# A change to a kernel

A Trainium2 kernel in Tile. Each change is traced through the code before it is run; then its result is given, and at the end why.

## The inputs

From the reference program:

~~~python
D_MODEL = 1024
BATCH = 1
SEQ = 512
DEPTH = 1
N_POOL_GROUPS = 4
POOL_GROUP_DIM = 128
POOL_WIDTH = N_POOL_GROUPS * POOL_GROUP_DIM
POOL_WINDOWS = (2, 4, 8, 16)
ATT_HEADS = 4
ATT_QK_DIM = 64
ATT_V_DIM = 2 * ATT_QK_DIM
ATT_QK_WIDTH = ATT_HEADS * 2 * ATT_QK_DIM
ATT_WIDTH = ATT_HEADS * ATT_V_DIM
Q_BLOCK = 128
REC_HEADS = 4
REC_K_DIM = 128
REC_V_DIM = 128
REC_K_WIDTH = REC_HEADS * REC_K_DIM
REC_WIDTH = REC_HEADS * REC_V_DIM
REC_CHUNK = 64
N_BRANCHES = 3
FFN_HIDDEN = ((math.ceil(8 * D_MODEL / 3) + 255) // 256) * 256
NORM_EPS = 1e-6
IN_SIZES = (
    POOL_WIDTH,
    ATT_QK_WIDTH, ATT_QK_WIDTH, ATT_WIDTH,
    REC_K_WIDTH, REC_K_WIDTH, REC_K_WIDTH,
    REC_WIDTH, REC_WIDTH,
    N_BRANCHES * D_MODEL,
)
IN_COLS = (POOL_WIDTH + 2 * ATT_QK_WIDTH + ATT_WIDTH + 3 * REC_K_WIDTH
           + 2 * REC_WIDTH + N_BRANCHES * D_MODEL)
kernel_name = "hybrid_pool_diffattn_hgrn2_encoder"
_drawn_inputs = setup_inputs
def setup_inputs(seed: int = 0) -> dict:
    key = jax.random.key(seed)
    ks = jax.random.split(key, 21)
    f32 = jnp.float32
    nrm = lambda k, shape: jax.random.normal(k, shape, f32)
    return {
        "x": nrm(ks[0], (BATCH, SEQ, D_MODEL)),
        "norm1_g": 1.0 + 0.02 * nrm(ks[1], (DEPTH, D_MODEL)),
        "w_in": nrm(ks[2], (DEPTH, D_MODEL, IN_COLS)) * D_MODEL ** -0.5,
        "pool_w": nrm(ks[3], (DEPTH, N_POOL_GROUPS, POOL_GROUP_DIM, POOL_GROUP_DIM)) * POOL_GROUP_DIM ** -0.5,
        "pool_scale": 1.0 + 0.1 * nrm(ks[4], (DEPTH, POOL_WIDTH)),
        "lam_q1": 0.1 * nrm(ks[5], (DEPTH, ATT_QK_DIM)),
        "lam_k1": 0.1 * nrm(ks[6], (DEPTH, ATT_QK_DIM)),
        "lam_q2": 0.1 * nrm(ks[7], (DEPTH, ATT_QK_DIM)),
        "lam_k2": 0.1 * nrm(ks[8], (DEPTH, ATT_QK_DIM)),
        "diff_norm_g": 1.0 + 0.02 * nrm(ks[9], (DEPTH, ATT_V_DIM)),
        "hgrn_lb": 0.5 * nrm(ks[10], (2, DEPTH, REC_K_WIDTH)),
        "hgrn_norm_g": 1.0 + 0.02 * nrm(ks[11], (DEPTH, REC_V_DIM)),
        "w_up_pool": nrm(ks[12], (DEPTH, POOL_WIDTH, D_MODEL)) * POOL_WIDTH ** -0.5,
        "w_up_attn": nrm(ks[13], (DEPTH, ATT_WIDTH, D_MODEL)) * ATT_WIDTH ** -0.5,
        "w_up_rec": nrm(ks[14], (DEPTH, REC_WIDTH, D_MODEL)) * REC_WIDTH ** -0.5,
        "w_out": nrm(ks[15], (DEPTH, D_MODEL, D_MODEL)) * D_MODEL ** -0.5,
        "norm2_g": 1.0 + 0.02 * nrm(ks[16], (DEPTH, D_MODEL)),
        "w_ffn_in": nrm(ks[17], (DEPTH, D_MODEL, 2 * FFN_HIDDEN)) * D_MODEL ** -0.5,
        "w_ffn_out": nrm(ks[18], (DEPTH, FFN_HIDDEN, D_MODEL)) * FFN_HIDDEN ** -0.5,
        "final_norm_g": 1.0 + 0.02 * nrm(ks[19], (D_MODEL,)),
    }
def setup_inputs(seed=0):
    import zlib
    import numpy as np
    out = dict(_drawn_inputs(seed))
    spreads = {}
    factors = {'lam_q1': 64.0,
     'lam_k2': 3.634,
     'diff_norm_g': 6.507,
     'hgrn_norm_g': 22.987,
     'norm2_g': 4.542,
     'final_norm_g': 8.061,
     'pool_scale': 3.42}
    for name, (base, spread) in spreads.items():
        noise = np.random.default_rng([zlib.crc32(name.encode()), seed]).standard_normal(out[name].shape)
        drawn = base * np.exp(spread * noise) if base else spread * noise
        out[name] = __import__('jax').numpy.asarray(drawn.astype(out[name].dtype))
    for name, factor in factors.items():
        out[name] = (out[name] * factor).astype(out[name].dtype)
    return out
~~~

## The kernel

This version passes the check below. Parts that the changes do not touch are left out, as marked.

~~~python
from contextlib import ExitStack, contextmanager
from itertools import islice
import numpy as np
import concourse.bass as bass
import concourse.tile as tile
from concourse import mybir
from concourse.masks import make_identity
from concourse._compat import with_exitstack
F32 = mybir.dt.float32
F32R = mybir.dt.float32r
U8 = mybir.dt.uint8
AF = mybir.ActivationFunctionType
ALU = mybir.AluOpType
PSUM = bass.MemoryType.PSUM
P = 128
S = 512
D = 1024
NB = S // P
# ... lines 19 to 24 left out
LEVELS = (1, 2, 4, 8, 16, 32, 64)
OFF = {n: 512 * i for i, n in enumerate(("u", "aq", "ak", "av", "rq", "rf", "rb", "ri", "rg"))}
GATE0 = 9 * 512
def strided(t, offset, dims):
    return bass.AP(tensor=t.tensor, offset=t.offset + offset, ap=[list(t.ap[0])] + [list(d) for d in dims])
class Pipe:
# ... lines 31 to 33 left out
    def mark(self, name):
        self.events[name] = self.t
    def run(self, streams):
        live = [[g, 0.0, None] for g in streams]
        while live:
            for s in live:
                if s[2] is not None and s[2][1] in self.events:
                    s[1] = max(s[1], self.events[s[2][1]] + s[2][2])
                    s[2] = None
            free = [s for s in live if s[2] is None]
            assert free, [s[2] for s in live]
            s = next((s for s in free if s[1] <= self.t), None)
            if s is None:
# ... lines 47 to 50 left out
            except StopIteration:
                live = [o for o in live if o is not s]
                continue
            s[1] = self.t
            if y is not None and y[0] == "w":
                s[1] = self.t + y[1]
            elif y is not None:
                s[2] = y
@with_exitstack
def encoder_kernel(ctx: ExitStack, tc: tile.TileContext, x, norm1_g, w_in, pool_w, pool_scale,
# ... lines 61 to 65 left out
    mark = pipe.mark
    def pool(name, bufs=1, **kw):
        return tc.tile_pool(name=name, bufs=bufs, **kw)
    def mm(out_, lhsT, rhs, start, stop, chain=False):
        i = nc.tensor.matmul(out_, lhsT=lhsT, rhs=rhs, start=start, stop=stop, skip_group_check=chain)
        tc.keep_in_program_order(i)
        n = 1
        for d in rhs.shape[1:]:
            n *= d
        pipe.t += max(0.107, n * 0.0004167 + 0.002) if rhs.dtype == F32R else max(0.216, n * 0.001667 + 0.004)
    def transpose(out_, in_, idn):
        tc.keep_in_program_order(nc.tensor.transpose(out_, in_, idn))
        pipe.t += 0.108
    def pad(where, nbytes, name):
        where.tile([P, nbytes // 4], F32, name=name, bufs=1)
    pad(ctx.enter_context(pool("top", side="right")), 192, "top")
    const = ctx.enter_context(pool("const"))
    wraw = ctx.enter_context(pool("wraw", 2))
    wsp = ctx.enter_context(pool("wsp", 3))
    small = ctx.enter_context(pool("small", 5))
    psum = ctx.enter_context(pool("psum", 3, space=PSUM))
    def bank(name, shape=(P, 512)):
        return psum.tile(list(shape), F32, name=name, bufs=2 if name == "tp" else 3)
# ... lines 89 to 93 left out
    ident = const.tile([P, P], F32, name="ident")
    make_identity(nc, ident)
# ... lines 96 to 99 left out
    masks = const.tile([P, len(LEVELS), P], U8, name="masks")
# ... lines 101 to 109 left out
    def rsqrt_eps(dst, mean):
        ms = small.tile([P, 8], F32, name="ms")[:, :mean.shape[1]]
        eng = nc.vector if mean.space == PSUM else nc.gpsimd
        eng.tensor_scalar(out=ms, in0=mean, scalar1=1.0, scalar2=EPS, op0=ALU.mult, op1=ALU.add)
        return pow_mhalf(dst, ms)
    LAST, FF = {}, {}
    class Chunk:
        def __init__(self, src, a, b, where=None):
            self.src, self.a, self.b, self.raw, self.left, self.where = src, a, b, None, 0, where
        def ready(self):
            return self.where is None or self.where in LAST
        def load(self):
            self.raw = (LAST[self.where] if self.where else wraw).tile([P, self.a, self.b], F32, name="raw")
# ... lines 123 to 132 left out
    def split_w(view, a, b, wpool=None, skip=0):
# ... lines 134 to 136 left out
        nc.scalar.copy(out=hi, in_=view)
        LAST["wlo"] = nc.vector.tensor_tensor(out=lo, in0=view, in1=hi.bitcast(F32), op=ALU.subtract).ins
        return hi, lo
    class Jobs:
# ... lines 141 to 153 left out
        def pump(self, need=()):
            while True:
                live = [c for c in self.chunks[:self.c] if c.left and not c.where]
                if self.c < len(self.chunks) and len(live) < 2 and self.chunks[self.c].ready():
# ... lines 158 to 160 left out
                    continue
                if self.p < len(self.parts):
                    p = self.parts[self.p]
                    if p.ready() and p.chunk.raw is not None and (p in need or p.wpool or self.held < self.limit):
# ... lines 165 to 167 left out
                        continue
# ... lines 169 to 178 left out
    class PairChunk:
# ... lines 180 to 182 left out
        def ready(self):
            return self.where is None or self.where in LAST
        def load(self):
            self.raw = (LAST[self.where] if self.where else wraw).tile([P, 2, KT, P], F32, name="raw")
# ... lines 187 to 190 left out
        def add(self):
            half = KT // 2 * P
            sums = self.sums = LAST["ws"].tile([P, 4, half], F32, name="sums", bufs=1)
            w11, w12 = strided(self.raw, 0, [[1, half]]), strided(self.raw, half, [[1, half]])
            nc.vector.tensor_tensor(out=strided(sums, 0, [[2 * half, 2], [1, half]]),
                                    in0=strided(self.raw, 0, [[3 * half, 2], [1, half]]),
                                    in1=strided(self.raw, 2 * half, [[0, 2], [1, half]]), op=ALU.add)
# ... lines 198 to 200 left out
    def behind(after):
        with ExitStack() as st:
            for i in after:
                st.enter_context(tc.issue_after(i))
            yield
    class PairPart:
# ... lines 207 to 210 left out
        def ready(self):
            after = self.chunk.after[self.which]
            return (after is None or after in FF) and (self.which in (0, 3) or "ws" in LAST)
# ... lines 214 to 217 left out
        def sums_and_split(self):
            k = KT // 2
            if self.which in (1, 2):
                if self.chunk.sums is None:
# ... lines 222 to 224 left out
                nc.scalar.copy(out=hi, in_=view)
# ... lines 226 to 236 left out
    def pair_parts(name, src1, src2, after=(None,) * 4, skip=0):
        ch = PairChunk(src1, src2)
        ch.name = name
        ch.after = after
        return [PairPart(ch, i, skip) for i in range(4)]
    def product(ps, part, n, r, start):
        terms = [(part.hi, r[0]), (part.hi, r[1]), (part.lo, r[0])]
        for i, (w, m) in enumerate(terms):
            for k in range(KT // 2):
                mm(ps, w[:, n, k, :], m[:, k, :], start and i == 0 and k == 0,
# ... lines 247 to 249 left out
    class Forms:
# ... lines 251 to 255 left out
        def make(self, pool_, full, v):
# ... lines 257 to 263 left out
            order = ("d", "n2", "n1", "n4")
# ... lines 265 to 268 left out
            def done(i):
                on_act = nc.scalar.copy(out=hi[:, i], in_=v[i]).ins
                setattr(self, order[i], (hi[:, i], lo[:, i]))
# ... lines 272 to 275 left out
            dve(stt, out=v[1], in0=v[0], scalar=-1.0, in1=f["r11"], op0=ALU.mult, op1=ALU.subtract)
# ... lines 277 to 279 left out
            dve(stt, out=v[3], in0=v[1], scalar=-1.0, in1=f["r21"], op0=ALU.mult, op1=ALU.subtract)
            done(0)
            FF["forms_end"] = done(3)
    class SplitForms(Forms):
        def make(self, pool_, work):
# ... lines 285 to 293 left out
            stt(out=v[:, 1], in0=v[:, 0], scalar=-1.0, in1=v[:, 1], op0=ALU.mult, op1=ALU.subtract)
            stt(out=v[:, 3], in0=v[:, 1], scalar=-1.0, in1=v[:, 3], op0=ALU.mult, op1=ALU.subtract)
            for i, n in ((1, "n2"), (2, "n1"), (0, "d"), (3, "n4")):
                nc.scalar.copy(out=hi[:, i], in_=v[:, i])
# ... lines 298 to 315 left out
    def quarter_parts(w, c0, n, where=None, skip=0):
        v = w.rearrange("(kt p) c -> p kt c", p=P)
        for c in range(0, n, 256):
            ch = Chunk(v[:, :, c0 + c:c0 + c + 256], KT, 256, where if c == 0 else None)
            yield slice(c, c + 256), [Part(ch, lambda raw, j=j: raw[:, j:j + 4, :], 4, 256, None, skip)
                                       for j in (0, 4)]
    def cols_mm(ps, part, r, nk, sub=0, lo_col=0, n=512, r_lo_last=False):
        c = slice(lo_col, lo_col + n)
        ws = slice(sub * P, sub * P + P)
# ... lines 325 to 327 left out
        for i, (w, m) in enumerate(terms):
            for k in range(nk):
                mm(ps[:, c], w[:, k, ws], m[:, k, c], i == 0 and k == 0, i == 2 and k == nk - 1)
                if k % 2:
                    yield
    def rows_mm(ps, a, bs, parts, per, ks=range(KT)):
        terms = [(a[0], "hi"), (a[1], "hi"), (a[0], "lo")]
        for i, (l, j) in enumerate(terms):
            for k in ks:
                mm(ps, l[:, k, bs], getattr(parts[k // per], j)[:, k % per, :],
# ... lines 338 to 340 left out
    def norm_rows(src, g_b, work, after=None):
        sq = work.tile([P, D], F32, name="hrow")
        ss = small.tile([P, 1], F32, name="ss")
        with tc.issue_after(after) if after is not None else ExitStack():
# ... lines 345 to 348 left out
        for half in range(2):
            cs = slice(half * 512, half * 512 + 512)
            on_dve = nc.vector.scalar_tensor_tensor(out=h[:, cs], in0=src[:, cs], scalar=rstd, in1=g_b[:, cs],
                                                    op0=ALU.mult, op1=ALU.mult).ins
        return h, on_dve, on_act
    def rows_T(h, hT, b, half, after=None, where="tp", full=None):
        hi, lo = hT
        pt = bank(where, (P, 4, P))
        for j in range(4):
            c = half * 4 + j
            transpose(pt[:, j, :], h[:, c * P:(c + 1) * P], ident)
        ks = slice(half * 4, half * 4 + 4)
        bs = slice(b * P, (b + 1) * P)
        on_act = nc.scalar.copy(out=hi[:, ks, bs], in_=pt).ins
        if full is not None:
            nc.scalar.copy(out=full[:, ks, bs], in_=pt)
        with tc.issue_after(after) if after is not None else ExitStack():
            LAST["hT_lo"] = nc.vector.tensor_tensor(out=lo[:, ks, bs], in0=pt, in1=hi[:, ks, bs].bitcast(F32),
# ... lines 367 to 388 left out
    held = None
    for b in range(NB):
# ... lines 391 to 393 left out
        with tc.issue_after(held) if held is not None else ExitStack():
# ... lines 395 to 409 left out
    maskf = xg.tile([P, len(LEVELS), P], F32, name="maskf")
    nc.sync.dma_start(out=maskf, in_=c_masks)
    def busy(n):
        ps = bank("mm")
        for _ in range(n):
            mm(ps[:, 0:P], ident, ident, True, True)
    busy(6)
    gt = bank("tp")
    transpose(gt[:, 0:KT], g_rows, ident[0:KT, 0:KT])
# ... lines 419 to 421 left out
    for half in range(2):
        gt = bank("rc", (P, 4, P))
        for j in range(4):
            transpose(gt[:, j, :], g_cols[:, half * 4 + j:half * 4 + j + 1].to_broadcast([P, P]), ident)
# ... lines 426 to 430 left out
    def first_split(after, lo_after=None):
        f = First()
        with behind((after,) if lo_after is None else (after, lo_after)):
# ... lines 434 to 437 left out
    for b in range(2):
        where = ("tp", "rc")[b]
        after = h01[1][1] if b == 0 else LAST["wlo"]
# ... lines 441 to 447 left out
    jobs.held = 3
    def small_vectors():
        vt = bank("tp")
        transpose(vt[:, 0:14], vecs, ident[0:14, 0:14])
        nc.vector.tensor_copy(out=vcol, in_=vt[:, 0:14])
        nc.vector.tensor_scalar(out=gain_a, in0=vcol[:, 12:13], scalar1=1.0 - (0.8 - 0.6), scalar2=None, op0=ALU.mult)
# ... lines 454 to 459 left out
        nc.vector.tensor_tensor(out=sm, in0=sm, in1=rs, op=ALU.mult)
        nc.vector.tensor_tensor(out=lb, in0=sm, in1=sm, op=ALU.subtract)
        nc.vector.tensor_scalar(out=om, in0=lb, scalar1=-1.0, scalar2=1.0, op0=ALU.mult, op1=ALU.add)
        lsum = xg.tile([P, 2], F32, name="lsum")
        ltmp = xg.tile([P, 64], F32, name="ltmp")
        for i in range(2):
            nc.vector.tensor_tensor_reduce(out=ltmp, in0=lam4[:, 2 * i, :], in1=lam4[:, 2 * i + 1, :], scale=1.0,
                                           scalar=0.0, op0=ALU.mult, op1=ALU.add, accum_out=lsum[:, i:i + 1])
# ... lines 468 to 470 left out
    ps0 = [bank("mm") for _ in range(3)]
# ... lines 472 to 477 left out
    with tc.issue_after(LAST["hT_lo"]):
        small_vectors()
        nc.vector.tensor_copy(out=masks, in_=maskf)
    st0.close()
    def head_norm(o_ps, tmp, gain, r0=None, bufs=2):
        og = tmp.tile([P, S], F32, name="og", bufs=bufs)
        sq = tmp.tile([P, S], F32, name="sqo", bufs=bufs)
# ... lines 485 to 487 left out
        sp = bank("tp")
        for b in range(NB):
            mm(sp[:, b:b + 1], sq[:, b * P:(b + 1) * P], onesD, True, True)
        r = small.tile([P, NB], F32, name="rso")
        if r0 is None:
            rsqrt_eps(r, sp[:, 0:NB])
        else:
            m = small.tile([P, NB], F32, name="mo")
            nc.vector.tensor_tensor(out=m, in0=sp[:, 0:NB], in1=r0, op=ALU.mult)
            nc.vector.tensor_tensor(out=m, in0=m, in1=r0, op=ALU.mult)
            nc.vector.tensor_scalar(out=m, in0=m, scalar1=EPS, scalar2=None, op0=ALU.add)
            pow_mhalf(r, m)
            nc.vector.tensor_tensor(out=r, in0=r, in1=r0, op=ALU.mult)
        yield ("w", 3.55)
        rb = bank("tp")
        for b in range(NB):
            transpose(rb[:, b * P:(b + 1) * P], r[:, b:b + 1].to_broadcast([P, P]), ident)
# ... lines 505 to 509 left out
    def gate_job(idx, dt):
        def body(part):
            ps = bank("mm")
# ... lines 513 to 517 left out
    def gate_pair_bodies(idx, dt):
# ... lines 519 to 521 left out
        def first(part):
            f = LAST["gforms"]
            c["x"], c["zy"] = bank("mm")[:, 0:256], bank("rc")
# ... lines 525 to 527 left out
            nc.scalar.copy(out=c["a"][:, 0:256], in_=c["x"])
            yield from product(c["zy"][:, 0:256], part, 1, f.r21, True)
        def second(part):
# ... lines 531 to 533 left out
            nc.scalar.copy(out=c["a"][:, 256:], in_=c["x"])
            yield from product(c["y"], part, 0, f.n1, True)
            FF["y1"] = (nc.scalar.copy(out=c["b"][:, 256:], in_=c["y"]).ins,)
        def third(part):
            f = LAST["gforms"]
            yield from product(c["x"], part, 0, f.d, False)
            nc.vector.tensor_tensor(out=c["b"][:, 256:], in0=c["x"], in1=c["b"][:, 256:], op=ALU.add)
            yield from product(c["y"], part, 1, f.r22, False)
            nc.vector.tensor_tensor(out=c["a"], in0=c["a"], in1=c["zy"], op=ALU.add)
        def fourth(part):
            sigmoid(c["b"][:, 256:], c["b"][:, 256:], -1.0)
            sigmoid(c["a"], c["a"])
            yield from product(c["x"], part, 0, LAST["gforms"].n4, False)
            sigmoid(c["b"][:, 0:256], c["x"], -1.0)
        return first, second, third, fourth
    def up_job(idx, dt, y, first, last_hl):
        def body(part):
            ps = bank("mm")
            yield from cols_mm(ps, part, y(), 4, dt % 2)
            sg = gate_sb.pop((idx, dt))
            if first:
                nc.vector.tensor_tensor(out=merged[:, dt, :], in0=ps, in1=sg, op=ALU.mult)
                return
            nc.vector.tensor_tensor(out=sg, in0=ps, in1=sg, op=ALU.mult)
            nc.vector.tensor_tensor(out=merged[:, dt, :], in0=merged[:, dt, :], in1=sg, op=ALU.add)
            if last_hl:
                hi, lo = last_hl()
                nc.scalar.copy(out=hi[:, dt, :], in_=merged[:, dt, :])
                nc.vector.tensor_tensor(out=lo[:, dt, :], in0=merged[:, dt, :],
                                        in1=hi[:, dt, :].bitcast(F32), op=ALU.subtract)
        return body
    class Branch:
        def __init__(self, idx, y, w_up, first=False, last_hl=None):
            self.idx, self.y, self.first, self.last_hl = idx, y, first, last_hl
            self.gates = col_parts(w_in2, KT, GATE0 + idx * D, D)
            self.ups = col_parts(w_up[0], 4, 0, D)
        def add_gates(self, dts):
            for dt in dts:
                jobs.add([next(self.gates)], gate_job(self.idx, dt))
        def add_gate_pairs(self, dts):
            for dt in dts:
                c0 = GATE0 + self.idx * D + dt * P
                parts = pair_parts(f"gate{self.idx}{dt}", *(w_cols[:, :, c:c + P] for c in (c0, c0 + P)), skip=64)
                for part, body in zip(parts, gate_pair_bodies(self.idx, dt)):
                    jobs.add([part], body)
        def add_ups(self, dts, skips=()):
            for dt in dts:
                if dt % 2 == 0:
                    self.part = next(self.ups)
                    self.part.skip = 64 if dt in skips else 0
                body = up_job(self.idx, dt, self.y, self.first, self.last_hl)
                jobs.add([self.part], body)
    fronts, sgs = {}, {}
    y_rec = new_y(yr)
    stR = ExitStack()
    rv = stR.enter_context(pool("rv"))
    rh = stR.enter_context(pool("rh", 2))
    rt = stR.enter_context(pool("rt", 2))
    v_rec = rv.tile([P, NB, 512], F32, name="v_rec")
    def front_tiles(h):
        fronts[h] = (rh.tile([P, 4, S], F32, name="kq", bufs=3),
                     rh.tile([P, 2, S], F32, name="f", bufs=3), rh.tile([P, S], F32, name="q", bufs=3))
    def front_evac(h, i, ps):
        kq, f, q = fronts[h]
        if i == 0:
            nc.scalar.activation(out=q, in_=ps, func=AF.Copy, scale=float(P) ** -0.5)
            return
        d = i - 1
        key = kq[:, 2 + d, :]
        nc.scalar.activation(out=f[:, d, :], in_=ps, func=AF.Sigmoid)
        nc.scalar.activation(out=key, in_=ps, func=AF.Sigmoid, scale=-1.0)
        j = d * 4 + h
        nc.vector.tensor_scalar(out=f[:, d, :], in0=f[:, d, :], scalar1=om[:, j:j + 1],
                                scalar2=lb[:, j:j + 1], op0=ALU.mult, op1=ALU.add)
        nc.vector.tensor_scalar(out=key, in0=key, scalar1=om[:, j:j + 1], scalar2=None, op0=ALU.mult)
    def first_front_job():
        front_tiles(0)
        for i in range(3):
            yield from cols_mm(ps0[i], first[i], hT, KT, 0, 256, 256)
            front_evac(0, i, ps0[i])
        mark("F0")
    def front_job(h, i):
# ... lines 616 to 622 stand in the diff
            front_evac(h, i, ps)
            if i == 2:
                mark(f"F{h}")
        return body
    def values_job(cs, evac, last):
        def body(*parts):
            for b in range(NB):
                ps = bank("mm")[:, 0:256]
                yield from rows_mm(ps, hT, slice(b * P, (b + 1) * P), parts, 4)
                evac(b, cs, ps)
            if last:
                mark(last)
        return body
    def v_rec_evac(b, cs, ps):
        nc.scalar.copy(out=v_rec[:, b, cs], in_=ps)
    def rec_gate_job(h):
        def body(part):
            ps = bank("mm")
            yield from cols_mm(ps, part, hT, KT)
            sg = rh.tile([P, S], F32, name="sg", bufs=3)
            nc.scalar.activation(out=sg, in_=ps, func=AF.Sigmoid)
            nc.vector.tensor_tensor(out=sg, in0=ps, in1=sg, op=ALU.mult)
            sgs[h] = sg
            mark(f"G{h}")
        return body
    def rec_scan(h):
        if h:
            yield ("e", f"S{h - 1}", 0.5)
        yield ("e", f"F{h}", 3.8)
# ... lines 652 to 658 stand in the diff
        def key_copy(n):
            kc = rh.tile([P, S], F32, name="kc", bufs=3)
            nc.scalar.copy(out=strided(kc, 0, [[2 * n, S // (2 * n)], [n, 2], [1, n]]),
# ... lines 662 to 687 stand in the diff
            nc.vector.tensor_tensor(out=xv, in0=xv, in1=tv, op=ALU.mult)
            if n < 64:
                kc = key_copy(2 * n)
            for off, o in ((0, tstep + 1), (S + n, 0)):
# ... lines 692 to 725 stand in the diff
        nc.vector.tensor_tensor(out=og, in0=og, in1=rbp, op=ALU.mult)
        nc.scalar.copy(out=y_rec[0][:, h, :], in_=og)
        nc.vector.tensor_tensor(out=y_rec[1][:, h, :], in0=og, in1=y_rec[0][:, h, :].bitcast(F32), op=ALU.subtract)
    cols = {n: col_parts(w_in2, KT, OFF[n] + P, 512 - P, P) for n in ("rq", "rf", "rb")}
    cols["rg"] = col_parts(w_in2, KT, OFF["rg"], 512, P)
    vparts = list(quarter_parts(w_in2, OFF["ri"], 512, None, 192))
    def add_front(h):
        for i, n in enumerate(("rq", "rf", "rb")):
            jobs.add([next(cols[n])], front_job(h, i))
    def add_rec_gate(h):
        jobs.add([next(cols["rg"])], rec_gate_job(h))
    br_rec = Branch(2, lambda: y_rec, w_up_rec, first=True)
    jobs.jobs.append((first, lambda *_: first_front_job()))
    add_front(1)
    add_front(2)
    add_rec_gate(0)
    for i, (cs, parts) in enumerate(vparts):
        jobs.add(parts, values_job(cs, v_rec_evac, "V" if i else None))
    add_rec_gate(1)
    add_front(3)
    add_rec_gate(2)
    add_rec_gate(3)
    br_rec.add_gates(range(4))
    n_rec = len(jobs.jobs)
    att = {}
    ATT = {}
    def att_front_job(h, what):
        top, bot = slice(0, 64), slice(64, 128)
        def body(part):
            if what == "aq":
                if h >= 2:
                    yield ("e", f"QK{h - 2}", 0.0)
                att[h] = {n: ATT["ah"].tile([P, S], F32R, name=n) for n in ("q0", "q1", "k0", "k1", "l0", "l1")}
            t = att[h]
            ps = bank("mm")
            yield from cols_mm(ps, part, hT, KT)
            if what == "aq":
                for n, own, other in (("q0", top, bot), ("q1", bot, top)):
                    nc.scalar.activation(out=t[n][own, :], in_=ps[own, :], func=AF.Copy, scale=-0.125)
                    nc.vector.scalar_tensor_tensor(out=t[n][other, :], in0=ps[own, :], scalar=-0.125,
                                                   in1=t[n][own, :].bitcast(F32), op0=ALU.mult, op1=ALU.subtract)
                return
            for n, l, own, other in (("k0", "l0", top, bot), ("k1", "l1", bot, top)):
                nc.scalar.copy(out=t[n][own, :], in_=ps[own, :])
                nc.scalar.copy(out=t[n][other, :], in_=ps[own, :])
                for rows in (own, other):
                    nc.vector.tensor_tensor(out=t[l][rows, :], in0=ps[own, :], in1=t[n][own, :].bitcast(F32),
                                            op=ALU.subtract)
            mark(f"AF{h}")
        return body
    def v_att_evac(b, cs, ps):
        vh, vl = ATT["v"]
        nc.scalar.copy(out=vh[:, b, cs], in_=ps)
        nc.vector.tensor_tensor(out=vl[:, b, cs], in0=ps, in1=vh[:, b, cs].bitcast(F32), op=ALU.subtract)
    def att_head(h):
        if h:
            yield ("e", f"T{h - 1}", 0.0)
        yield ("e", f"AF{h}", 4.4)
        t = att.pop(h)
        at, (vh, vl), aT, y_attn = ATT["at"], ATT["v"], ATT["aT"], ATT["y"]
        strip = ATT["strip"].tile([P, 896], F32, name="strip")
        nc.sync.dma_start(out=strip, in_=c_dist[h])
        zz = at.tile([P, NB, 2], F32, name="zz")
        rr = at.tile([P, NB, 2], F32, name="rr")
        probs = {}
        def scores(i):
            bs = slice(i * P, (i + 1) * P)
            mx = small.tile([P, 2], F32, name="mx")
            ex = []
            for c in range(2):
                ps = bank("rc")
                mm(ps, t[f"q{c}"][:, bs], t[f"k{c}"], True, False)
                mm(ps, t[f"q{c}"][:, bs], t[f"l{c}"], False, True)
                s = at.tile([P, S], F32, name=f"s{c}")
                nc.vector.tensor_tensor_reduce(out=s, in0=strip[:, 384 - P * i:896 - P * i], in1=ps, scale=1.0,
                                               scalar=3.0e38, op0=ALU.add, op1=ALU.min, accum_out=mx[:, c:c + 1])
                nc.scalar.activation(out=s, in_=s, func=AF.Exp, scale=-1.0, bias=mx[:, c:c + 1],
                                     accum_out=zz[:, i, c:c + 1])
                ex.append(s)
            nc.vector.reciprocal(out=rr[:, i, :], in_=zz[:, i, :])
            co = small.tile([P, 1], F32, name="co")
            nc.vector.scalar_tensor_tensor(out=co, in0=zz[:, i, 0:1], scalar=nlam, in1=rr[:, i, 1:2],
                                           op0=ALU.mult, op1=ALU.mult)
            nc.vector.scalar_tensor_tensor(out=ex[0], in0=ex[1], scalar=co, in1=ex[0], op0=ALU.mult, op1=ALU.add)
            probs[i] = ex[0]
        def turn(i):
            bs = slice(i * P, (i + 1) * P)
            p = probs.pop(i)
            pt = bank("tp", (P, NB, P))
            for k in range(NB):
                transpose(pt[:, k, :], p[:, k * P:(k + 1) * P], ident)
            nc.scalar.copy(out=aT[0][:, :, bs], in_=pt)
            nc.vector.tensor_tensor(out=aT[1][:, :, bs], in0=pt, in1=aT[0][:, :, bs].bitcast(F32), op=ALU.subtract)
        scores(0)
        for i in range(NB):
            yield ("w", 2.5)
            if i + 1 < NB:
                scores(i + 1)
            else:
                mark(f"QK{h}")
# ... lines 826 to 829 left out
        mark(f"T{h}")
        yield ("e", "VA", 1.5)
        yield ("w", 1.5)
        ps = bank("rc")
        es = slice(h * P, (h + 1) * P)
        terms = [(vh, aT[0]), (vl, aT[0]), (vh, aT[1])]
        for i, (a, r) in enumerate(terms):
            for k in range(NB):
                mm(ps, a[:, k, es], r[:, k, :], i == 0 and k == 0, i == 2 and k == NB - 1)
            yield
        mark(f"PV{h}")
        og, rbp = yield from head_norm(ps, at, gain_a, rr[:, :, 0], 1)
        nc.vector.tensor_tensor(out=og, in0=og, in1=rbp, op=ALU.mult)
        nc.scalar.copy(out=y_attn[0][:, h, :], in_=og)
# ... lines 844 to 860 left out
    POOL = {}
    PAD = 16
    def pool_job(g, win):
        def body(part):
            pt2, rc = POOL["t"], POOL["rc"]
            ps = bank("mm")
# ... lines 867 to 870 left out
            nc.scalar.copy(out=u[:, PAD:PAD + S], in_=ps)
            cur, lo_t, hi_t = u, -PAD, S + PAD
            m = 1
            while m < win:
# ... lines 875 to 883 left out
            nc.vector.tensor_tensor(out=d, in0=cur[:, PAD:PAD + S], in1=rc[:, g, :], op=ALU.mult)
            nc.vector.tensor_tensor(out=d, in0=d, in1=u[:, PAD:PAD + S], op=ALU.subtract)
            hi, lo = (pt2.tile([P, S], F32R, name=n) for n in ("dhi", "dlo"))
            nc.scalar.copy(out=hi, in_=d)
            nc.vector.tensor_tensor(out=lo, in0=d, in1=hi.bitcast(F32), op=ALU.subtract)
            POOL[g] = hi, lo
            mark(f"U{g}")
        return body
    def pool_mix():
        whi, wlo = POOL["wp"]
        nc.scalar.copy(out=whi, in_=POOL["w"])
        nc.vector.tensor_tensor(out=wlo, in0=POOL["w"], in1=whi.bitcast(F32), op=ALU.subtract)
        for g in range(4):
            yield ("e", f"U{g}", 9.3)
            ps = bank("rc")
            hi, lo = POOL.pop(g)
            for i, (w, r) in enumerate(((whi, hi), (whi, lo), (wlo, hi))):
                mm(ps, w[:, g, :], r, i == 0, i == 2)
            y = POOL["y"]
            nc.scalar.activation(out=y[0][:, g, :], in_=ps, func=AF.Copy, scale=pscale[:, g:g + 1])
            nc.vector.scalar_tensor_tensor(out=y[1][:, g, :], in0=ps, scalar=pscale[:, g:g + 1],
                                           in1=y[0][:, g, :].bitcast(F32), op0=ALU.mult, op1=ALU.subtract)
        mark("M")
# ... lines 907 to 926 left out
    def out_quarter_job(cs, first):
        def body(*parts):
            m, x2 = LAST["m"], LAST["x2"]
            pss = {}
            for b in range(3 if first else 0):
                pss[b] = bank("mm")[:, 0:256]
                yield from rows_mm(pss[b], m, slice(b * P, (b + 1) * P), parts, 4, range(KT - 2))
            for b in range(NB):
                ps = pss.get(b)
                if ps is None:
                    ps = bank("mm")[:, 0:256]
                yield from rows_mm(ps, m, slice(b * P, (b + 1) * P), parts, 4, range(KT - 2 if b in pss else 0, KT))
                nc.vector.tensor_tensor(out=x2[:, b, cs], in0=x2[:, b, cs], in1=ps, op=ALU.add)
        return body
    def out_last_job():
        def body(*parts):
            for b in range(NB):
                ps = bank("mm")
                yield from rows_mm(ps, LAST["m"], slice(b * P, (b + 1) * P), parts, 2)
# ... lines 946 to 948 left out
                mark(f"N{b}")
        return body
    def norm2_stream():
        for b in range(NB):
# ... lines 953 to 957 left out
            mark(f"H{b}")
# ... lines 959 to 961 left out
        def tile(self, *a, **k):
            return LAST["wp"].tile(*a, **k)
# ... lines 964 to 966 left out
    def ffn_pair_evac(j, pg, pu):
        sl = FF["t"].tile([P, S], F32, name="silu")
        nc.scalar.activation(out=sl, in_=pg, func=AF.Silu)
        nc.vector.tensor_tensor(out=hid_of(j), in0=pu, in1=sl, op=ALU.mult)
# ... lines 971 to 973 left out
    def ffn_start_job(p1, u0, g0):
        yield ("e", "H1", 1.3)
        yield from pair_bodies[1][0](p1)
        FF["first"] = [bank("mm"), bank("rc")]
# ... lines 978 to 993 left out
    def ffn_pair_bodies(j):
        c = {}
        def first(part):
            f = FF["forms"]
            c["x"], c["zy"] = bank("mm")[:, 0:256], bank("rc")
            c["u"] = FF["t"].tile([P, S], F32, name="u")
            yield from product(c["x"], part, 0, f.r11, True)
            nc.scalar.copy(out=c["u"][:, 0:256], in_=c["x"])
            yield from product(c["zy"][:, 0:256], part, 1, f.r21, True)
            if j == 4:
                w = part.hi.rearrange("p n k c -> p (n k c)")
                for skip in (0, 16):
                    mm(bank("tp"), w[:, 0:P], w[:, skip:skip + 512], True, True)
        def second(part):
# ... lines 1008 to 1014 left out
            nc.scalar.copy(out=c["u"][:, 256:], in_=c["x"])
            yield from product(y, part, 0, f.n1, True)
            FF["y1"] = (nc.scalar.copy(out=c["g"], in_=y).ins,)
# ... lines 1018 to 1030 left out
        def fourth(part):
# ... lines 1032 to 1034 left out
            nc.vector.tensor_tensor(out=hid_of(j), in0=c["sl"], in1=c["u"], op=ALU.mult)
# ... lines 1036 to 1040 left out
    after = {1: (None, None, "forms_mid", "forms_mid"), 2: ("g1",) * 4, 3: ("s12_2",) * 4}
# ... lines 1042 to 1057 left out
    def hid_split(i):
# ... lines 1059 to 1063 left out
        nc.scalar.copy(out=hi, in_=view)
# ... lines 1065 to 1071 left out
    def out_sums(b, c0, w, col, out_=None):
# ... lines 1073 to 1077 left out
        nc.vector.tensor_tensor(out=x if out_ is None else out_, in0=x, in1=FF["g"][:, c0:c0 + w], op=ALU.mult)
        return sq
    def out_eps(b):
        s = FF["stats"][:, 4 * b:4 * b + 1]
        nc.vector.tensor_scalar(out=s, in0=s, scalar1=1.0, scalar2=EPS, op0=ALU.mult, op1=ALU.add)
    def out_rstd(b, n):
        st = [FF["stats"][:, 4 * b + i:4 * b + i + 1] for i in range(n)]
        ms = small.tile([P, 1], F32, name="ss2")
        if n == 2:
            on_dve = nc.vector.tensor_tensor(out=ms, in0=st[0], in1=st[1], op=ALU.add).ins
        else:
            on_dve = nc.vector.scalar_tensor_tensor(out=ms, in0=st[1], scalar=st[0], in1=st[2],
# ... lines 1090 to 1093 left out
    def out_store(b, rstd, src=None):
# ... lines 1095 to 1097 left out
        nc.vector.tensor_scalar(out=c, in0=c if src is None else src, scalar1=rstd, scalar2=None, op0=ALU.mult)
# ... lines 1099 to 1118 left out
    def sv_left(g, n):
        v, nt = SV[g][n], NT[g]
        if g == "B":
            hi, lo = (wsp.tile([P, 1088], F32R, name=m)[:, 0:512].rearrange("p (a b) -> p a b", a=nt)
                      for m in ("whi", "wlo"))
            nc.scalar.copy(out=hi, in_=v)
# ... lines 1125 to 1127 left out
    def sv_right(g, n):
        v = SV[g][n]
        if g == "B":
            hi, lo = (LAST["ws"].tile([P, 2, S], F32R, name=m) for m in ("shi", "slo"))
            nc.scalar.copy(out=hi, in_=v)
# ... lines 1133 to 1135 left out
        for ks in (slice(0, 2), slice(2, 4)):
            hi, lo = t[:, 0:4, :][:, ks, :], t[:, 4:8, :][:, ks, :]
            nc.scalar.copy(out=hi, in_=v[:, ks, :])
            nc.vector.tensor_tensor(out=lo, in0=v[:, ks, :], in1=hi.bitcast(F32), op=ALU.subtract)
# ... lines 1140 to 1161 left out
    def sv_d_n1(g):
        v = SV[g]
        v["d"] = LAST["ws"].tile([P, NS, 512], F32, name="sums", bufs=1) if g == "A" else FF["hid"][2][:, 6:8, :]
# ... lines 1165 to 1167 left out
    def sv_n2(g):
        v = SV[g]
        v["n2"] = v["r11"]
        stt(out=v["n2"], in0=v["d"], scalar=-1.0, in1=v["r11"], op0=ALU.mult, op1=ALU.subtract)
    def sv_n4(g):
        v = SV[g]
        v["n4"] = v["r21"]
        stt(out=v["n4"], in0=v["n2"], scalar=-1.0, in1=v["r21"], op0=ALU.mult, op1=ALU.subtract)
# ... lines 1176 to 1201 left out
    def plain_job(i):
        def body(*parts):
            if i == 0:
                names = ("mm", "rc", "mm", "rc", "tp", "tp", "mm", "rc")
                FF["acc"] = {o: bank(n) for o, n in zip(ORDER, names)}
# ... lines 1207 to 1209 left out
            for n, (b, h) in enumerate(ORDER):
                acc, bs = FF["acc"][b, h], slice(b * P, (b + 1) * P)
                for kk in range(2):
                    for m, (a, j) in enumerate([(0, "hi"), (1, "hi"), (0, "lo")]):
                        mm(acc, t[a][:, kk, bs], getattr(parts[h], j)[:, kk, :], (i, kk, m) == (0, 0, 0),
# ... lines 1215 to 1221 left out
    def sv_product(ps, n, i, start, stop, cols=slice(0, 512)):
        bs = slice(i * P, (i + 1) * P)
        terms = [(g, a, j) for g in ("A", "B") for a, j in ((0, 0), (1, 0), (0, 1))]
        for m, (g, a, j) in enumerate(terms):
            for k in range(NT[g]):
                mm(ps, LEFT[n, g][a][:, k, bs], RIGHT[n, g][j][:, k, cols], start and (m, k) == (0, 0),
                   stop and m == len(terms) - 1 and k == NT[g] - 1, True)
    def seven_job():
        acc = FF["acc"]
        x = [bank("mm"), bank("rc")]
        y = [bank("mm"), bank("rc")]
# ... lines 1233 to 1298 left out
        own = bank("tp")
        src = FF["t"].tile([P, S], F32, name="u")
        first, second = slice(0, 256), slice(256, 512)
# ... lines 1302 to 1305 left out
        sv_product(own[:, second], 7, 1, True, True, second)
        out_add(3, 256, own[:, second], ALU.subtract)
# ... lines 1308 to 1315 left out
        jobs.add([Part(ch, lambda raw, h=h: raw[:, :, h * 512:h * 512 + 512], 2, 512) for h in range(2)], plain_job(i))
# ... lines 1317 to 1323 left out
    with ExitStack() as st:
        ap1 = st.enter_context(pool("ap1"))
        ATT["ah"] = st.enter_context(pool("ah", 2))
        ATT["at"] = st.enter_context(pool("at", 2))
        ATT["strip"] = st.enter_context(pool("strip", 2))
        ATT["y"] = new_y(ya)
        ATT["v"] = (ap1.tile([P, NB, 512], F32R, name="va_hi"), ap1.tile([P, NB, 512], F32R, name="va_lo"))
        ATT["aT"] = (ap1.tile([P, NB, S], F32R, name="aT_hi"), ap1.tile([P, NB, S], F32R, name="aT_lo"))
        pipe.run([att_head(h) for h in range(HEADS)] + [jobs.stream(n_att - n_rec)])
    stY.close()
    with ExitStack() as sty:
        POOL["y"] = new_y(sty.enter_context(pool("yp", side="right")))
        with ExitStack() as st:
            pp = st.enter_context(pool("pp"))
            POOL["t"] = st.enter_context(pool("pt2", 2))
# ... lines 1339 to 1341 left out
            POOL["rc"] = pp.tile([P, 4, S], F32, name="rcnt")
            nc.sync.dma_start(out=POOL["rc"], in_=c_rcnt.rearrange("o g t -> o (g t)").broadcast_to([P, 4 * S])
# ... lines 1344 to 1348 left out
        with ExitStack() as st:
            LAST["gforms"].make(fm, st.enter_context(pool("gwork")))
# ... lines 1351 to 1364 left out
    LAST["x2"] = ctx.enter_context(pool("x2p")).tile([P, NB, D], F32, name="x2")
# ... lines 1366 to 1375 left out
    with ExitStack() as st:
        OUT["w"] = st.enter_context(pool("nw", 2))
        OUT["g"] = st.enter_context(pool("ng")).tile([P, D], F32, name="g2b")
        nc.sync.dma_start(out=OUT["g"], in_=norm2_g.broadcast_to([P, D]))
        LAST["pl"] = st.enter_context(pool("pl"))
# ... lines 1381 to 1385 left out
    with ExitStack() as st:
        sums = hp2.tile([P, KT, S], F32, name="hid2")
        FF["forms"].make(st.enter_context(pool("forms")), full, sums)
# ... lines 1389 to 1400 left out
def _shape_constants():
    i = np.arange(P)
    s, t = i[:, None], i[None, :]
    masks = np.stack([((s // (2 * n)) == (t // (2 * n))) & ((s // n) != (t // n)) for n in LEVELS], axis=1)
# ... lines 1405 to 1408 left out
    rc = []
    for w in WINDOWS:
        lo = np.clip(t - w // 2, 0, S - 1)
        hi = np.clip(t + w // 2 - 1, 0, S - 1)
        rc.append(1.0 / (hi - lo + 1))
    return {"c_masks": masks.astype(np.float32), "c_dist": dist.astype(np.float32),
            "c_rcnt": np.stack(rc)[None].astype(np.float32)}
# ... lines 1416 to 1436 left out
~~~

## The check

Each version is built for the chip and then run in the instruction-level simulator with its race detector on. The run must end, and the outputs must be finite and agree with the reference within bounds. A version can fail by a data race, a semaphore race, a deadlock, NaN or inf, wrong values, a read of memory that it has not written, or a refusal by the build. The simulator fills memory that was never written with NaN and refuses most reads of bytes that still belong to an earlier tile. Tile gives a tile its slot at its first write; tiles of one tag take their slots in the order in which the code first writes them, while other ready work may be reordered; a deadlock over slots is found when the kernel is built. The race detector takes semaphore waits and drains, with what follows from them, as order. Queue order serves between TensorE's matmuls and transposes, except in the row-tile case below; on another engine it does not order a compute instruction's write after an earlier compute instruction's read, whatever the distance. It also counts as data races, when nothing orders them, two engines on one PSUM bank and 32-partition quadrant, reads included; two matmuls from different row tiles of one tiling mode into one bank and quadrant; and two Pool instructions in which different Q7 cores both read or both write the same 16 partitions, the cores being counted from each operand's start partition. A wait on an engine's compute instruction covers its earlier compute instructions. Most reads of SBUF or PSUM bytes last written under another tensor's name are refused, padding included.

## Change 1, to the kernel above

~~~diff
--- before.py
+++ after.py
@@ -616,7 +616,7 @@
         def body(part):
             if i == 0:
                 if h >= 3:
-                    yield ("e", f"S{h - 3}", 0.0)
+                    yield ("e", f"O{h - 3}", 0.0)
                 front_tiles(h)
             ps = bank("mm")
             yield from cols_mm(ps, part, hT, KT)
@@ -652,7 +652,9 @@
         kq, f, q = fronts[h]
         kd = rh.tile([P, S], F32, name="kc", bufs=3)
         pyr = rh.tile([P, 2, S], F32, name="pyr")
-        pt = rh.tile([P, NB, S], F32, name="pt", bufs=3)
+        pt = rh.tile([P, NB, P], F32, name="pt", bufs=3)
+        kT = rh.tile([P, 6, P], F32, name="kT", bufs=2)
+        st = rh.tile([P, 6, P], F32, name="st", bufs=2)
         nc.vector.tensor_tensor(out=kd, in0=kq[:, 2, :], in1=kq[:, 3, :], op=ALU.add)
         nc.vector.tensor_tensor(out=kq[:, 0, :], in0=q, in1=f[:, 1, :], op=ALU.mult)
         nc.vector.tensor_tensor(out=kq[:, 1, :], in0=q, in1=f[:, 0, :], op=ALU.mult)
@@ -662,26 +664,21 @@
                            in_=strided(kq, 2 * S, [[2 * n, S // (2 * n)], [S + n, 2], [1, n]]))
             return kc
         kc = key_copy(1)
-        diag = strided(pt, 0, [[S + P, NB], [1, P]])
         yield ("w", 1.1)
         ps = bank("rc", (P, NB, P))
         for b in range(NB):
             bs = slice(b * P, (b + 1) * P)
             mm(ps[:, b, :], kd[:, bs], q[:, bs], True, True)
-        nc.scalar.copy(out=diag, in_=ps)
+        nc.scalar.copy(out=pt, in_=ps)
         yield ("w", 0.8)
         tot, toff, tstep, poff = f, 0, S, 0
         n = 1
-        while n < 256:
+        while n < P:
             nb2 = S // (2 * n)
             ps = bank("rc", (P, NB, P))
             for b in range(NB):
-                if n <= 64:
-                    ks = kc[:, b * P:(b + 1) * P]
-                    qs = strided(kq, b * P, [[2 * n, P // (2 * n)], [S + n, 2], [1, n]])
-                else:
-                    ks = kq[:, 2 + b % 2, b * P:(b + 1) * P]
-                    qs = kq[:, 1 - b % 2, (b ^ 1) * P:((b ^ 1) + 1) * P]
+                ks = kc[:, b * P:(b + 1) * P]
+                qs = strided(kq, b * P, [[2 * n, P // (2 * n)], [S + n, 2], [1, n]])
                 mm(ps[:, b, :], ks, qs, True, True)
             xv = strided(kq, 2 * S, [[2 * n, nb2], [S + n, 2], [1, n]])
             tv = strided(tot, toff + 1, [[2, nb2], [tstep - 1, 2], [0, n]])
@@ -692,34 +689,51 @@
                 xv = strided(kq, off, [[2 * n, nb2], [1, n]])
                 tv = strided(tot, toff + o, [[2, nb2], [0, n]])
                 nc.vector.tensor_tensor(out=xv, in0=xv, in1=tv, op=ALU.mult)
-            if n < 128:
-                pv = strided(pyr, poff, [[S, 2], [1, nb2]])
-                a = strided(tot, toff, [[tstep, 2], [2, nb2]])
-                c = strided(tot, toff + 1, [[tstep, 2], [2, nb2]])
-                nc.vector.tensor_tensor(out=pv, in0=a, in1=c, op=ALU.mult)
-                tot, toff, tstep = pyr, poff, S
-                poff += nb2
-            if n <= 64:
-                m = masks[:, LEVELS.index(n), :].rearrange("p (o t) -> p o t", o=1).to_broadcast([P, NB, P])
-                nc.vector.copy_predicated(out=diag, mask=m, data=ps)
-            else:
-                nc.scalar.copy(out=strided(pt, P, [[2 * S + 2 * P, 2], [S - P, 2], [1, P]]), in_=ps)
+            pv = strided(pyr, poff, [[S, 2], [1, nb2]])
+            a = strided(tot, toff, [[tstep, 2], [2, nb2]])
+            c = strided(tot, toff + 1, [[tstep, 2], [2, nb2]])
+            nc.vector.tensor_tensor(out=pv, in0=a, in1=c, op=ALU.mult)
+            tot, toff, tstep = pyr, poff, S
+            poff += nb2
+            m = masks[:, LEVELS.index(n), :].rearrange("p (o t) -> p o t", o=1).to_broadcast([P, NB, P])
+            nc.vector.copy_predicated(out=pt, mask=m, data=ps)
             n *= 2
-            yield ("w", 2.7 if n <= 128 else 2.4)
+            yield ("w", 2.7 if n < P else 1.2)
         for d in range(2):
-            ps = bank("rc", (P, 2, 256))
-            ts = slice(256 * (1 - d), 256 * (1 - d) + 256)
-            for j in range(2):
-                b = 2 * d + j
-                mm(ps[:, j, :], kq[:, 2 + d, b * P:(b + 1) * P], kq[:, 1 - d, ts], True, True)
-            nc.scalar.copy(out=pt[:, 2 * d:2 * d + 2, ts], in_=ps)
+            ps = bank("rc", (P, NB, P))
+            for j in range(3):
+                b = j + d
+                transpose(ps[:, j, :], kq[:, 2 + d, b * P:(b + 1) * P], ident)
+            nc.scalar.copy(out=kT[:, 3 * d:3 * d + 3, :], in_=ps[:, 0:3, :])
         mark(f"S{h}")
         yield ("e", "V", 0.8)
-        yield ("w", 0.9)
+        yield ("w", 1.0)
+        vs = [v_rec[:, b, h * P:(h + 1) * P] for b in range(NB)]
+        for d in range(2):
+            ps = bank("rc", (P, NB, P))
+            order = (0, 1, 2) if d == 0 else (2, 1, 0)
+            for j in order:
+                mm(ps[:, j, :], kT[:, 3 * d + j, :], vs[j + d], True, True)
+            for prev, j in zip((None,) + order, order):
+                own = st[:, 3 * d + j, :]
+                if prev is None:
+                    nc.scalar.copy(out=own, in_=ps[:, j, :])
+                    continue
+                total = strided(pyr, toff + d * S + j + d, [[1, 1]])
+                nc.vector.scalar_tensor_tensor(out=own, in0=st[:, 3 * d + prev, :], scalar=total, in1=ps[:, j, :],
+                                               op0=ALU.mult, op1=ALU.add)
+        yield ("w", 1.6)
         ps = bank("rc")
         for b in range(NB):
-            mm(ps, v_rec[:, b, h * P:(h + 1) * P], pt[:, b, :], b == 0, b == NB - 1)
-            yield
+            o = ps[:, b * P:(b + 1) * P]
+            mm(o, vs[b], pt[:, b, :], True, False)
+            for d in range(2):
+                if 0 <= b - 1 + 2 * d < NB:
+                    j = b - 1 if d == 0 else b
+                    mm(o, st[:, 3 * d + j, :], kq[:, 1 - d, b * P:(b + 1) * P], False, b == (0 if d else 3) or d == 1)
+            if b == 1:
+                yield
+        mark(f"O{h}")
         og, rbp = yield from head_norm(ps, rt, gain_r)
         yield ("e", f"G{h}", 0.0)
         nc.vector.tensor_tensor(out=og, in0=og, in1=sgs.pop(h), op=ALU.mult)
~~~

### Trace

**1. Hunks in order.**
- `front_job`: the wait of head 3 before `front_tiles(3)` moves from event `S0` to `O0`. Tags `kq`, `f` and `q` have 3 slots each.
- Tiles: `pt` shrinks from [P,4,512] to [P,4,128]. New tags `kT` and `st` are [P,6,128] with 2 slots each. `pyr` keeps no `bufs` argument.
- Diagonal product: `ps` is copied to the whole of `pt`, and the strided `diag` goes.
- Levels: the loop now runs n = 1..64 and the n = 128 branches go. The last wait is 1.2.
- The cross-block quarter matmuls become six transposes into `kT`, then `S{h}`.
- After `V`: six matmuls `kT`×`vs`, a recurrence into `st` with totals from `pyr`, 4+6 output matmuls into one `rc` bank, and a new mark `O{h}`.

**2. Arithmetic of the states.** At n=64, `poff` is 256+128+64+32+16+8 = 504, and four totals land at 504..507 of each 512-wide row, inside `pyr`. The scalar offset `toff + d*S + j + d` names block j for d=0 and block j+1 for d=1. The forward chain is st[j] = total_j·st[j-1] + kᵀv for j = 0,1,2. The backward chain runs 2,1,0 on blocks 3,2,1. `kq[:,2]` is scaled to block ends and `kq[:,3]` to block starts after n=64, so both recurrences are right.

**3. Output trips.** At b=0 only d=1 qualifies: j=0, `st[3]` (block 1), stop true. At b=1, d=0 uses `st[0]` without stop and d=1 uses `st[4]` with stop. At b=3 only d=0 qualifies: `st[2]`, stop true. Every group closes before the next `start=True` in that bank. The Trainium skill's PSUM page says such a start clears bits over the bank but leaves data, so finished columns survive.

**4. Operands.** `scalar_tensor_tensor` reads `st` in SBUF, one PSUM input and a [P,1] scalar from `pyr`, so it has a single PSUM tensor. Transposes are fp32 into an fp32 bank. Each `st` part is written before its successor reads it, and all of `kT`'s six slices are copied. `pt` is wholly written before the masked copies. Per partition `pt` falls from 24 KiB to 6 KiB, while `kT` and `st` add 12 KiB, so space shrinks.

**5. Does the `O0` wait hang the trace?** `O0` needs `V`. The jobs are queued as front 0, 1, 2, gate 0, the two value jobs (the last marks `V`), gate 1, then front 3. `V` precedes front 3, and `mark(f"O{h}")` comes before the wait on `G`. The event graph closes, and `kq` of head 0 has its last reads traced before `front_tiles(3)`.

**6. Which lifetimes now cross `V`?** Formerly only `pt` (3 slots) was read after `yield ("e", "V", 0.8)`. Now `kT`, `pyr` and `kq` are too. `pyr` comes from `rh = stR.enter_context(pool("rh", 2))`, so it has two slots. The read `total = strided(pyr, toff + ...)` follows `V`. Question: does head 2 write its `pyr` and need it on TensorE before head 0 passes `V`?

**7. Timeline from the `Pipe` clock.** Matmuls advance `pipe.t` by 0.2154 (F32R, 512 columns), 0.1087 (F32R, 256 columns) or 0.217 (F32, 128 columns). `first_front_job` is 72×0.1087 = 7.8, so `F0` is near 7.8, counted, like the times below, from the start of the recurrent `pipe.run`. Scan 0 starts at 11.6 plus a yield lag of about 0.2. Its diagonal product is near 13.1 and n=1 near 15.0. Each level then costs 2.7 + 0.87 + 0.2 ≈ 3.8, so n=64 starts near 37.7. The transposes end near 40.6, which is `S0`.
Scan 1 starts after `S0`+0.5, as `F1`+3.8 (about 31.5) has passed. The same length gives `S1` near 70. Scan 2 starts near 70.7, its n=1 is near 73.9, n=2 near 77.7 and n=4 near 81.5.

**8. Where `V` falls.** Job time is 7.8 + 6×5.17 (fronts 1 and 2) + 5.17 (gate 0) + 2×4×24×0.1087 = 20.9 for values, about 64.9. Two whole scans take 7.6 each from the same clock, and scan 2's first levels about 2.6 to 3.5. `V` is near 83, and head 0's state matmuls come after +0.8 and +1.0, near 85. The unseen body of `jobs.stream` could add weight waits, which would only push `V` later. The recurrent `pipe.run` call and `rows_mm`'s yields are left out; the attention call puts heads before the jobs stream, and that order is assumed here.

**9. The slot.** Scan 2's n=1 does the third first write of tag `pyr`, and both slots are held by heads 0 and 1, whose `total` reads are traced later. In scan 2, level n=2 multiplies `kq` by `tv` from `pyr`, and `kc = key_copy(4)` takes that result. Hence the n=4 matmuls (traced near 81.5) need `pyr` of head 2. They stand before head 0's `mm(ps[:, j, :], kT[...], vs[j + d], ...)` (near 85), and `tc.keep_in_program_order(i)` fixes that order on TensorE.
The cycle is: n=4 matmul of head 2 → `pyr` slot → release of head 0's `pyr` → its `scalar_tensor_tensor` → its state matmul → (queue order) the n=4 matmul of head 2. Reordering elsewhere cannot break it, since both matmuls are pinned.

**10. Does the old code avoid this?** It read `pyr` only up to n=128, all before `S0`, so head 0's slot was free long before scan 2. Its `pt` with `bufs=3` fits a third scan starting before `V`.

**11. `kT` and `st` with two slots.** Head 2's `kT` is first written near 99, after head 0's state matmuls near 85, so that count is enough on this clock. `st` is written only after `V`, head by head. The `ps` banks of `rc` are drained by copies that follow in the same step.

**12. Weighing.** Values, operands, bank use and space come out clean. The lengthened life of `pyr` on two slots closes a cycle with TensorE program order, by a margin of about one level (some 4 µs) on the estimated clock. The forecast is a slot deadlock reported while the kernel is built; the remaining doubt is the unseen stream order and yield points.

Verdict before the run: it deadlocks (chance of passing: 27 in 100).

### Result

The version deadlocked.

~~~text
DeadlockException: Deadlock detected!
Tile strip_2706 (needed by I-2707, InstDMACopy from kernel.py::801) is waiting for a slot of tag 'strip' (without tag= or offset=, a tile's tag is its name) of pool 'strip' (bufs=2); all of that tag's slots are held by strip_2063, strip_2374.
Tile pyr_1085 (needed by I-1132, InstTensorTensor from kernel.py::695) is waiting for a slot of tag 'pyr' (without tag= or offset=, a tile's tag is its name) of pool 'rh' (bufs=2); all of that tag's slots are held by pyr_524, pyr_786.
Tile raw_1233 (needed by I-1234, InstDMACopy from kernel.py::123) is waiting for a slot of tag 'raw' (without tag= or offset=, a tile's tag is its name) of pool 'wraw' (bufs=2); all of that tag's slots are held by raw_1055, raw_1061.
Tile whi_1229 (needed by I-1231, InstTensorCopy from kernel.py::137) is waiting for a slot of tag 'whi' (without tag= or offset=, a tile's tag is its name) of pool 'wsp' (bufs=3); all of that tag's slots are held by whi_1051, whi_1057, whi_897.
If the tiles on a line above must be live at the same time, raise bufs= for their tag or give some of them another tag.
  line 1446, in kernel: with _tile.TileContext(nc, schedule_with_timeline_sim=True) as tc:
~~~

## Trying a fix

Steps 6 to 10 found this fault. pyr_1085 is head 2's tile, and pyr_524 and pyr_786 are heads 0 and 1's, filling bufs=2. The strip, raw and whi lines are likely the queue behind it. One repair is a third slot for tag pyr.

~~~diff
--- before.py
+++ after.py
@@ -652,5 +652,5 @@
         kq, f, q = fronts[h]
         kd = rh.tile([P, S], F32, name="kc", bufs=3)
-        pyr = rh.tile([P, 2, S], F32, name="pyr")
+        pyr = rh.tile([P, 2, S], F32, name="pyr", bufs=3)
         pt = rh.tile([P, NB, P], F32, name="pt", bufs=3)
         kT = rh.tile([P, 6, P], F32, name="kT", bufs=2)
~~~

Head 2 then writes its own pyr slot while heads 0 and 1 keep their totals past V, and head 3 needs values that come after O0. The slot adds 4 KiB per partition against 6 KiB freed on balance by the change. kT with two slots is the next risk if V falls after scan 2's transposes, but the clock of the trace leaves about 16 µs. Wrong values hidden by the deadlock remain possible. Chance of passing: 84 in 100.

The patched version passed the check.

The pass confirms that a third `pyr` slot clears the deadlock, with `kT` and `st` still at two slots; it does not confirm the clock margins, and the patched version was not run on a chip. The patch cures the fault for the check and adds no order. It gives up 4 KiB per partition. Copying each head's four totals to a small tile of its own before `V` is another place to mend; no run tested it.

## Why change 1 failed

The deciding rule combines two orders. The message's slot rule keeps a tile waiting until an older tile of its tag is released, and the code's `tc.keep_in_program_order(i)` pins the TensorE matmuls in the order of the trace. When all slots of the tag are held, and each one's release stands, in that order, behind a matmul that itself needs the waiting tile, none of these releases can therefore come.

Before the change, every read of `pyr` was traced before `S{h}` and none waited for `V`, so two slots were enough.

On a chip. The build stops while the instructions are being ordered, so no program exists and nothing reaches a chip.

The trace in hindsight. The forecast was right, and by the real cause. Step 9 decided it, with steps 6 to 8 giving the order. The message confirms it, and the pass of the patched version, with one more `pyr` slot and nothing else, bears it out.

Step 6 is false in "only `pt` (3 slots) was read": `sg`, also of pool `rh` with three slots, was read after `V` through `sgs.pop(h)`.

Step 11 is false in "drained by copies that follow in the same step": in each state bank one slice goes by copy and two by `scalar_tensor_tensor`, and the output bank, with a `yield` among its matmuls, is handed to `head_norm`, whose lines that read it are left out. Its finding that two slots are enough for `kT` and `st` agrees with the pass.

The clock figures of steps 7 and 8 recount correctly as times from the start of the recurrent `pipe.run`, but they and step 11's rest on left-out `Pipe` and `Jobs` lines and an assumed stream order. The results bear out the TensorE order that step 9 needs, but do not show the stream order itself.

To carry over. When a change makes a later phase, held back by an event, read a tile that used to die earlier, count how many tiles of that tag are first written in the code before the oldest one's late read. If they are more than its slots, look for work that needs the newest tile and that a pinned order or a data dependency puts ahead of that read: if no other slot of the tag comes free first, the wait is then a cycle.
